# A change to a kernel

A Trainium2 kernel in raw Bass. Each change is traced through the code before it is run; then its result is given, and at the end why.

## The inputs

From the reference program:

~~~python
D_MODEL = 1024
BATCH = 1
SEQ = 1024
DEPTH = 1
MIX_WIDTH = 2 * D_MODEL
HEAD_DIM = 128
GDN_HEADS = 6
MLSTM_HEADS = 6
MEM_HEADS = 4
GDN_W = GDN_HEADS * HEAD_DIM
MLSTM_W = MLSTM_HEADS * HEAD_DIM
MEM_W = MEM_HEADS * HEAD_DIM
N_MEM = 256
CONV_WIDTH = 4
CHUNK = 64
EPS = 1e-6
SPLITS = [GDN_W, GDN_W, GDN_W, GDN_HEADS, GDN_HEADS, GDN_W,
          MLSTM_W, MLSTM_W, MLSTM_W, MLSTM_HEADS, MLSTM_HEADS, MLSTM_W, MLSTM_W,
          MEM_W, MEM_W]
IN_COLS = 4 * GDN_W + 2 * GDN_HEADS + 5 * MLSTM_W + 2 * MLSTM_HEADS + 2 * MEM_W
kernel_name = 'hybrid_gdn_mlstm_memxattn_block'
_drawn_inputs = setup_inputs
def setup_inputs(seed: int = 0) -> dict:
    key = jax.random.key(seed)
    ks = jax.random.split(key, 16)
    f32 = jnp.float32
    nrm = jax.random.normal
    x = nrm(ks[0], (BATCH, SEQ, D_MODEL), f32)
    mem = nrm(ks[1], (BATCH, N_MEM, D_MODEL), f32)
    norm_g = 1.0 + 0.02 * nrm(ks[2], (DEPTH, D_MODEL), f32)
    w_in = nrm(ks[3], (DEPTH, D_MODEL, IN_COLS), f32) * D_MODEL ** -0.5
    conv_w = nrm(ks[4], (DEPTH, CONV_WIDTH, 3 * GDN_W), f32) * CONV_WIDTH ** -0.5
    gdn_a_log = jnp.log(jax.random.uniform(ks[5], (DEPTH, GDN_HEADS), f32, minval=1.0, maxval=16.0))
    dt = jnp.exp(jax.random.uniform(ks[6], (DEPTH, GDN_HEADS), f32,
                                    minval=math_log(1e-3), maxval=math_log(1e-1)))
    gdn_dt_bias = dt + jnp.log(-jnp.expm1(-dt))
    gdn_norm_g = 1.0 + 0.02 * nrm(ks[7], (DEPTH, HEAD_DIM), f32)
    mlstm_i_bias = 0.1 * nrm(ks[8], (DEPTH, MLSTM_HEADS), f32)
    mlstm_f_bias = jax.random.uniform(ks[9], (DEPTH, MLSTM_HEADS), f32, minval=3.0, maxval=6.0)
    mlstm_norm_g = 1.0 + 0.02 * nrm(ks[10], (DEPTH, MLSTM_HEADS, HEAD_DIM), f32)
    mem_norm_g = 1.0 + 0.02 * nrm(ks[11], (DEPTH, D_MODEL), f32)
    w_mem_kv = nrm(ks[12], (DEPTH, D_MODEL, 2 * MEM_W), f32) * D_MODEL ** -0.5
    w_out = nrm(ks[13], (DEPTH, MIX_WIDTH, D_MODEL), f32) * MIX_WIDTH ** -0.5
    final_norm_g = 1.0 + 0.02 * nrm(ks[14], (D_MODEL,), f32)
    return {'x': x, 'mem': mem, 'norm_g': norm_g, 'w_in': w_in, 'conv_w': conv_w,
            'gdn_a_log': gdn_a_log, 'gdn_dt_bias': gdn_dt_bias, 'gdn_norm_g': gdn_norm_g,
            'mlstm_i_bias': mlstm_i_bias, 'mlstm_f_bias': mlstm_f_bias, 'mlstm_norm_g': mlstm_norm_g,
            'mem_norm_g': mem_norm_g, 'w_mem_kv': w_mem_kv, 'w_out': w_out,
            'final_norm_g': final_norm_g}
def setup_inputs(seed=0):
    import zlib
    import numpy as np
    out = dict(_drawn_inputs(seed))
    spreads = {}
    factors = {'norm_g': 2.989,
     'gdn_a_log': 3.04,
     'gdn_norm_g': 136.571,
     'mlstm_i_bias': 64.0,
     'mlstm_norm_g': 149.86,
     'mem_norm_g': 36.602,
     'final_norm_g': 23.864}
    for name, (base, spread) in spreads.items():
        noise = np.random.default_rng([zlib.crc32(name.encode()), seed]).standard_normal(out[name].shape)
        drawn = base * np.exp(spread * noise) if base else spread * noise
        out[name] = __import__('jax').numpy.asarray(drawn.astype(out[name].dtype))
    for name, factor in factors.items():
        out[name] = (out[name] * factor).astype(out[name].dtype)
    return out
~~~

## The kernel

This version passes the check below. Parts that the changes do not touch are left out, as marked.

~~~python
from contextlib import ExitStack
import concourse.bass as bass
import numpy as np
from concourse import mybir
F32 = mybir.dt.float32
F32R = mybir.dt.float32r
ALU = mybir.AluOpType
ACT = mybir.ActivationFunctionType
AX = mybir.AxisListType
P = 128
D_MODEL = 1024
SEQ = 1024
N_MEM = 256
MIX = 2 * D_MODEL
KT = D_MODEL // P
NC = SEQ // P
HALF = 512
GH, MH, XH = 6, 6, 4
HEADS = GH + MH + XH
GW, MW, XW = GH * P, MH * P, XH * P
EPS = 1e-6
SCALE = float(P) ** -0.5
WIDTHS = [GW, GW, GW, GH, GH, GW, MW, MW, MW, MH, MH, MW, MW, XW, XW]
(G_Q, G_K, G_V, G_A, G_B, G_Z, M_Q, M_K, M_V, M_I, M_F, M_O, M_Z, X_Q, X_Z, IN_COLS) = \
    [int(v) for v in np.cumsum([0] + WIDTHS)]
GDN, MLSTM, MEM = range(3)
BLOCKS = {GDN: [G_Q, G_K, G_V, G_Z], MLSTM: [M_Q, M_K, M_V, M_O, M_Z], MEM: [X_Q, X_Z]}
SLOTS = {GDN: [0, 1, 0, 1], MLSTM: [0, 1, 2, 0, 1], MEM: [0, 1]}
TERMS = 3
UNIT = KT * TERMS
LEVELS = 7
R_GA, R_MF, R_GB, R_MI = 0, 32, 64, 96
T_G, T_E, T_F, T_L, T_X, T_NE, NTAB = 0, 1, 2, 3, 4, 5, 6
PAST = 3
def uses(slot, head, block):
    kind, h = head
    n = SLOTS[kind][:block + 1].count(slot)
    if slot == 2:
        return 1 + h + n
    return {GDN: 2 * h, MLSTM: 2 * GH + 2 * h, MEM: 2 * GH + 2 * MH + h}[kind] + n + KV_USES
KV_USES = 4
UNITS = {GDN: 8, MLSTM: 10, MEM: 4}
def units_before(head):
    kind, h = head
    return PRE_UNITS + {GDN: 8 * h, MLSTM: 8 * GH + 10 * h, MEM: 8 * GH + 10 * MH + 4 * h}[kind]
PRE_UNITS = 2 * XH + 2
ALL_UNITS = PRE_UNITS + 8 * GH + 10 * MH + 4 * XH
FILL = {
    GDN: [("decay", 32), ("sums", 44), ("pairs", 8), ("a0", 2)] + [(f"b{l}", 4) for l in range(1, LEVELS)]
         + [(f"t{l}", 4) for l in range(1, LEVELS - 1)]
         + [(f"{s}{c}", n) for c in range(NC) for s, n in (("r", 3), ("y", 2), ("s", 2))] + [("turn", 6)],
    MLSTM: [("v", 16), ("decay", 16), ("pairs", 24), ("k", 16), ("o", 16)]
           + [(f"c{c}", 8) for c in range(NC)] + [("turn", 24)],
    MEM: [("v", 8), ("scores", 8), ("probs", 40), ("out", 24)],
    (MLSTM, MEM): [("v", 8), ("decay", 8), ("pairs", 4), ("k", 4), ("o", 4)] + [(f"c{c}", 5) for c in range(NC)]
                  + [("turn", 24)],
}
def order(kind):
    if kind == GDN:
        s = ["decay", "sums", "pairs", "a0"]
        for l in range(1, LEVELS):
            s += [f"b{l}"] + [f"t{l}"] * (l < LEVELS - 1)
        for c in range(NC):
            s += [f"r{c}", f"y{c}", f"s{c}"]
        return s + ["turn"]
    if kind == MLSTM:
        return ["v", "decay", "pairs", "k", "o"] + [f"c{c}" for c in range(NC)] + ["turn"]
    return ["v", "scores", "probs", "out"]
def plan(kind, nxt):
    total = UNITS[nxt] * UNIT if nxt is not None else 0
    fill, done, out = dict(FILL.get((kind, nxt), FILL[kind])), 0, {}
    for s in order(kind):
        done = min(total, done + fill[s])
        out[s] = done
    out["end"] = total
    return out
class Steps:
    def __init__(self, eng, sem, base=0):
        self.eng, self.sem, self.base, self.n = eng, sem, base, 0
    def done(self, ins):
        self.n += 1
        ins.then_inc(self.sem, 1)
        self.eng.wait_ge(self.sem, self.base + self.n)
def build(nc, x, mem, norm_g, w_in, conv_w, a_log, dt_bias, gdn_g, i_bias, f_bias, mlstm_g,
          mem_g, w_kv, w_out, final_g, out, mixed):
    ctx = ExitStack()
    with ctx:
        place = [16640]
        def sb(name, shape, dt=F32, offset=None):
            size = (4 * int(np.prod(shape[1:])) + 31) // 32 * 32
            if offset is None:
                offset = place[0]
                place[0] += size
            return nc.alloc_sbuf_tensor_at(name, shape, dt, offset=offset)
        def sem(name):
            return ctx.enter_context(nc.semaphore(name))
        def flat(t):
            return t[:, :, :, :].rearrange("p a b c -> p (a b c)")
        def over(ap, n):
            return ap.unsqueeze(2).broadcast_to([P, ap.shape[1], n])
        def each(ap, n):
            return ap.unsqueeze(1).broadcast_to([P, n, ap.shape[1]])
        ident = sb("ident", [P, P])
        upper = sb("upper", [P, P])
        later = sb("later", [P, P])
        ones = sb("ones", [P, P])
# ... lines 107 to 114 left out
        ht = sb("ht", [P, NTAB, NC])
# ... lines 116 to 120 left out
        sm = sb("sm", [P, 12, 16])
# ... lines 122 to 143 left out
        dd = sb("dd", [P, NC, 2, P])
# ... lines 145 to 149 left out
        qk = sb("qk", [P, NC, 2, P])
# ... lines 151 to 156 left out
        fk = sb("fk", [P, NC, P])
# ... lines 158 to 163 left out
        def early(name, shape, dt=F32):
            t = sb(name, shape, dt, offset=spot[0])
            spot[0] += (4 * int(np.prod(shape[1:])) + 31) // 32 * 32
            assert spot[0] <= work_end, name
            return t
# ... lines 169 to 178 left out
        TILE = 4 * D_MODEL
        raw2_at = (raw_at + 8 * (PAST + SEQ) + 31) // 32 * 32
        def tile(name, at, dt=F32R):
            return sb(name, [P, KT, P], dt, offset=at)
        wo_lo = [sb("wo_lo", [P, KT, D_MODEL], F32R, offset=spare_at), xn_lo]
        wo_raw = [sb(f"wo_raw{i}", [P, KT, D_MODEL], offset=at) for i, at in enumerate((spare_at, xn_lo_at))]
        wo_hi = [[sb(f"wo_hi{k}", [P, D_MODEL], F32R, offset=late_at + i * TILE)
                  for k, i in enumerate((2, 5, 8, 0, 1, 3, 4, 6))], [xn_hi[:, k, :] for k in range(KT)]]
        mx_hi = [tile(f"mx_hi{i}", at) for i, at in enumerate((spare_at + 8 * TILE, dd_at, pair_at, raw_at))]
        mx_lo = [tile(f"mx_lo{i}", at) for i, at in enumerate((raw2_at, dd_at + TILE, pair_at + TILE, raw_at + TILE))]
        mx_raw = [tile("mx_raw0", raw2_at + 2 * TILE, F32), vt[:, :].rearrange("p (k t) -> p k t", k=KT)]
        x_t = [sb("x_t0", [P, D_MODEL], offset=raw2_at + TILE), sb("x_t1", [P, D_MODEL], offset=late_at + 7 * TILE)]
        y = [sb("y0", [P, D_MODEL], offset=sz_at), sb("y1", [P, D_MODEL], offset=mix_at)]
        fg_row = sb("fg_row", [P, D_MODEL], offset=kv_at)
        y_sq = sb("y_sq", [P, D_MODEL], offset=kv_at + 4 * D_MODEL)
        ps = nc.alloc_psum_tensor("ps", [P, 8, HALF], F32)
        names = """consts tiny g_zero gw_zero x_loaded0 x_loaded1 x_square x_rstd x_scaled x_turned x_hi
            x_lo rowz_loaded grows gate_act gate_rows gate_turned gate_tab gate_sum gate_exp gate_m
            gate_beta pool_early pool_turn params_turned params_out unit_done unit_out head_done mix_stored
            g_tab g_conv g_silu g_sq g_gu g_ss g_sse g_rk g_w g_decay g_exp g_dd g_kq g_pair g_kt g_fk
            g_vt g_nv g_mt0 g_m0 g_a g_x g_b g_m g_c g_mt g_xz g_ks g_qs g_r g_y g_z g_up g_att g_s
            g_cq g_o g_osq g_oms g_ors g_og g_ot g_dve
            m_tab m_qk m_sig m_gate m_gu m_v m_ve m_decay m_exp m_dd m_pair m_pm m_k m_fk m_o m_sg
            m_up m_s m_qc m_cq m_pv m_nd m_h m_hsq m_ms m_rs m_og m_ot m_dve
            x_kv x_q x_silu x_v x_vm x_sc x_max x_nb x_p x_pn x_pt x_ptc x_o x_dve
            o_load o_load0 o_load1 o_load2 o_load3 o_hi o_lo o_fg o_mx0 o_mx1 o_mhi o_mlo o_x0 o_x1
            o_used o_y o_sq o_ms o_rs o_out o_st0 o_st1 early_dve early_pool early_act""".split()
        S = {n: sem(n) for n in names}
        w_loaded = [sem(f"w_loaded{s}") for s in range(3)]
        w_hi_done = [sem(f"w_hi_done{s}") for s in range(3)]
        w_split = [sem(f"w_split{s}") for s in range(3)]
        w_cols = w_in.rearrange("(k p) n -> p k n", p=P)
        kv_cols = w_kv.rearrange("(k p) n -> p k n", p=P)
        wo_rows = w_out.rearrange("(k p) n -> p k n", p=P)
        mixed_cols = mixed.rearrange("(k p) t -> p k t", p=P)
        def mixed_load(sp, pair, i):
            half = i // 2
            sp.dma_start(mx_raw[i % 2][:, :, :], mixed_cols[:, half * KT:(half + 1) * KT,
                                                           bass.ds(pair * 2 * P + i % 2 * P, P)])\
                .then_inc(S[f"o_mx{i % 2}"], 16)
        TILES = [(mem, 0), (mem, 1)] + [(x, t) for t in range(NC)]
        def halves(t, l):
            v = t[:, :, :].rearrange("p c (n two b) -> p c n two b", two=2, b=1 << l)
            return v[:, :, :, 0, :], v[:, :, :, 1, :]
        def halves_of(t, c, l):
            v = t[:, c, :].rearrange("p (n two b) -> p n two b", two=2, b=1 << l)
            return v[:, :, 0, :], v[:, :, 1, :]
        def x_of(l):
            return xx[0] if l == LEVELS - 1 else xx[1]
        def packed(bank, l):
            return ps[:, bank, :].rearrange("p (c n b) -> p c n b", c=NC, b=1 << l)
# ... lines 230 to 232 left out
            def load(slot, n, src):
                if n is not None:
                    sp.wait_ge(w_split[slot], n)
                sp.dma_start(w_raw[slot][:, :, :], src).then_inc(w_loaded[slot], 16)
            def head_blocks(kind, h):
                for b, (first, slot) in enumerate(zip(BLOCKS[kind], SLOTS[kind])):
                    load(slot, uses(slot, (kind, h), b) - 1,
                         w_cols[:, :, bass.ds(h * P + first, P)])
            def x_tile(i):
                src, t = TILES[i]
                if i >= 2:
                    sp.wait_ge(S["x_scaled"], i - 1)
                sp.dma_start(x_in[:, i % 2, :], src[t * P:(t + 1) * P, :]).then_inc(S[f"x_loaded{i % 2}"], 16)
# ... lines 246 to 299 left out
                def load(i):
                    if ahead:
                        sp.wait_ge(S["o_mlo"], 4 * pair + 3 + i)
                        mixed_load(sp, pair + 1, i)
# ... lines 304 to 317 left out
        def _(pool):
            def split_hi(slot, n, loaded, free):
                pool.wait_ge(w_loaded[slot], loaded)
                if free is not None:
                    pool.wait_ge(S["unit_done"], free)
                plain()
                pool.tensor_copy(w_hi[slot][:, :, :], w_raw[slot][:, :, :]).then_inc(w_hi_done[slot], 1)
            def plain():
                pool.sem_inc(S["pool_turn"], 1)
# ... lines 327 to 360 left out
            def start_split(nxt):
                if nxt is not None and nxt[0] == MLSTM:
                    n = uses(2, nxt, 2)
                    split_hi(2, n, 48 + n * 16, units_before(nxt) - 4)
            def gdn(h, nxt):
                pool.wait_ge(S["g_tab"], h + 1)
                pool.tensor_tensor(gu[:, :, :], each(upper[:, :], NC), over(ht[:, T_G, :], P), ALU.mult)\
                    .then_inc(S["g_gu"], 1)
                start_split(nxt)
                pool.memset(xx[0][:, :, :], 0.0).then_inc(S["g_xz"], 1)
                pool.tensor_copy(minv[:, :, :], each(ident[:, :], NC)).then_inc(S["g_m0"], 1)
                pool.wait_ge(S["g_sse"], h + 1)
                pool.tensor_tensor(sm[:, 1, :], sm[:, 0, :], minus_half[:, :], ALU.pow).then_inc(S["g_rk"], 1)
                pool.wait_ge(S["g_pair"], 4 * h + 4)
                pool.tensor_tensor(minv_t[:, :, :], pair[:, :, 0, :], each(first_t[:, :], NC), ALU.mult)\
                    .then_inc(S["pool_early"], 1)
# ... lines 377 to 398 left out
            def memory(h):
                pool.wait_ge(S["head_done"], h + GH + MH + 1)
                plain()
                pool.tensor_copy(hkv[:, 0, :], kv[:, bass.ds(h, 1), :].rearrange("p a m -> p (a m)"))
                pool.tensor_copy(hkv[:, 1, :], kv[:, bass.ds(h + XH, 1), :].rearrange("p a m -> p (a m)"))\
                    .then_inc(S["x_kv"], 1)
                pool.wait_ge(S["unit_out"], units_before((MEM, h)) + 2)
                plain()
                pool.tensor_copy(vt[:, :], raw[:, 0, PAST:]).then_inc(S["x_q"], 1)
# ... lines 408 to 419 left out
        def _(act):
            def unit_copy(head, u, free):
                act.wait_ge(S["unit_done"], units_before(head) + u + 1)
                b, half = u // 2, u % 2
                if half == 0:
                    free(b)
                act.activation(raw[:, b, PAST + half * HALF:PAST + (half + 1) * HALF], ps[:, half, :], ACT.Copy)\
                    .then_inc(S["unit_out"], 1)
            def advance(nxt, st, upto, free, more=True):
                while (st[0] + 1) * UNIT <= upto:
                    u = st[0]
                    st[0] += 1
                    unit_copy(nxt, u, free)
                    slot = SLOTS[nxt[0]][u // 2]
                    if u % 2 and slot < 2 and more:
                        n = uses(slot, nxt, u // 2) + 1
                        act.wait_ge(w_loaded[slot], 16 * n)
                        act.activation(w_hi[slot][:, :, :], w_raw[slot][:, :, :], ACT.Copy).then_inc(w_hi_done[slot], 1)
            def split_hi(slot, n, loaded, free):
                act.wait_ge(w_loaded[slot], loaded)
                if free is not None:
                    act.wait_ge(S["unit_done"], free)
                act.activation(w_hi[slot][:, :, :], w_raw[slot][:, :, :], ACT.Copy).then_inc(w_hi_done[slot], 1)
            early = Steps(act, S["early_act"])
# ... lines 444 to 485 left out
            st = [0]
            advance((GDN, 0), st, UNITS[GDN] * UNIT, lambda b: None)
            act.wait_ge(S["gate_tab"], 1)
            act.wait_ge(S["gate_turned"], 3)
# ... lines 490 to 493 left out
                .then_inc(S["gate_exp"], 1)
            act.wait_ge(S["gate_sum"], 1)
            act.activation(tab[:, :, T_E:T_L + 1, :].rearrange("p h k c -> p k h c"),
                           ps[:, 7, 0:3 * 96].rearrange("p (k h c) -> p k h c", k=3, h=GH + MH), ACT.Exp)\
                .then_inc(S["gate_exp"], 1)
            dd_spare = flat(dd)[:, SEQ:].rearrange("p (c t) -> p c t", c=NC)
            def squares(ready, base, src, spare, c, out):
                act.wait_ge(ready, base + c + 1)
                act.activation(spare[:, c, :], src[:, c, :], ACT.Square, accum_out=sm[:, 8, c:c + 1]).then_inc(out, 1)
            def gdn(h, nxt):
                cum, st = plan(GDN, nxt and nxt[0]), [0]
                def free(b):
                    if b < 3:
                        act.wait_ge(S["g_conv"], 3 * h + b + 1)
                act.wait_ge(S["head_done"], h + 1)
                for b, (src, dst) in enumerate(((flat(pair)[:, 0:SEQ], qk[:, :, 1, :]), (flat(pair)[:, SEQ:], qk[:, :, 0, :]))):
                    act.wait_ge(S["g_conv"], 3 * h + b + 1)
                    act.activation(dst, src.rearrange("p (c t) -> p c t", c=NC), ACT.Silu).then_inc(S["g_silu"], 1)
                    act.wait_ge(S["g_silu"], 4 * h + b + 1)
                    act.activation(dd[:, :, 1 - b, :], dst, ACT.Square).then_inc(S["g_sq"], 1)
                    advance(nxt, st, min(2 * (b + 1) * UNIT, cum["sums"]), free)
                for half in range(2):
                    act.wait_ge(S["g_decay"], 2 * h + half + 1)
                    act.activation(xx[1][:, 4 * half:4 * half + 4, :],
                                   ps[:, 6 + half, :].rearrange("p (c t) -> p c t", c=4), ACT.Exp)\
                        .then_inc(S["g_exp"], 1)
                act.wait_ge(S["g_conv"], 3 * h + 3)
                act.activation(vt[:, :].rearrange("p (c t) -> p c t", c=NC), nv[:, :, :], ACT.Silu).then_inc(S["g_silu"], 1)
                act.wait_ge(S["unit_out"], units_before((GDN, h)) + 8)
                act.activation(sz[:, :], raw[:, 3, PAST:], ACT.Silu).then_inc(S["g_silu"], 1)
                for l in range(1, LEVELS):
                    advance(nxt, st, cum[f"b{l}"], free)
                for c in range(NC):
                    advance(nxt, st, cum[f"r{c}"], free)
                    if c:
                        act.wait_ge(S["g_qs"], 7 * h + c)
                        if c > 2:
                            act.wait_ge(S["g_o"], 8 * h + c - 1)
                        act.activation(carried[:, c % 2, 0:P], ps[:, 3, 0:P], ACT.Copy, scale=ht[:, T_E, c:c + 1])\
                            .then_inc(S["g_cq"], 1)
                        squares(S["g_o"], 8 * h, gu, xx[0], c - 1, S["g_osq"])
                squares(S["g_o"], 8 * h, gu, xx[0], NC - 1, S["g_osq"])
                advance(nxt, st, cum["end"], free)
                act.wait_ge(S["head_done"], h + 2)
                act.dma_start(mixed[bass.ds(h * P, P), :], mix[:, :]).then_inc(S["mix_stored"], 16)
            def mlstm(h, nxt):
                cum, st = plan(MLSTM, nxt and nxt[0]), [0]
                def free(b):
                    if b < 2:
                        act.wait_ge(S["m_qk"], 2 * h + b + 1)
                    elif b == 2:
                        act.wait_ge(S["m_v"], 2 * h + 2)
                    elif b == 4:
                        act.wait_ge(S["m_gate"], h + 1)
# ... lines 548 to 580 left out
            def weights_hi(k):
                half, i = divmod(k, KT)
                if k == 0:
                    act.wait_ge(S["o_load"], 32)
                if k == 3:
                    act.wait_ge(S["unit_done"], ALL_UNITS)
                if half == 1 and i % 2 == 0:
                    act.wait_ge(S[f"o_load{i // 2}"], 16)
                act.activation(wo_hi[half][i][:, :], wo_raw[half][:, i, :], ACT.Copy).then_inc(S["o_hi"], 1)
            def mixed_hi(pair, i):
                act.wait_ge(S[f"o_mx{i % 2}"], 16 * (2 * pair + i // 2 + 1))
                act.activation(mx_hi[i][:, :, :], mx_raw[i % 2][:, :, :], ACT.Copy).then_inc(S["o_mhi"], 1)
            def memory(h, nxt, more):
                cum, st = plan(MEM, nxt and nxt[0]), [0]
                def free(b):
                    if b == 0:
                        act.wait_ge(S["x_q"], h + 1)
# ... lines 598 to 644 left out
            def out_pair(pair, ahead):
                def split(i):
                    if ahead:
                        act.wait_ge(S["o_used"], 4 * pair + i + 1)
                        mixed_hi(pair + 1, i)
                split(0)
                split(1)
                for r in range(2):
                    act.wait_ge(S["o_y"], 2 * pair + r + 1)
                    act.activation(y_sq[:, :], y[r][:, :], ACT.Square, accum_out=sm[:, 2, 0:1]).then_inc(S["o_sq"], 1)
                    split(2 + r)
            with act.Fori(0, NC // 2 - 1) as pair_n:
# ... lines 657 to 659 left out
        def _(dve):
            def split_lo(slot, n):
                dve.wait_ge(w_hi_done[slot], n)
                dve.tensor_tensor(w_lo[slot][:, :, :], w_raw[slot][:, :, :], w_hi[slot][:, :, :].bitcast(F32),
                                  ALU.subtract).then_inc(w_split[slot], 1)
            def advance(nxt, st, upto, more=True):
                while (st[0] + 1) * UNIT <= upto:
                    u = st[0]
                    st[0] += 1
                    slot = SLOTS[nxt[0]][u // 2]
                    if u % 2 and slot < 2 and more:
                        split_lo(slot, uses(slot, nxt, u // 2) + 1)
# ... lines 672 to 703 left out
            dve.wait_ge(S["gate_act"], 1)
            dve.tensor_scalar(u_row[0:64, :], e_row[0:64, :], 1.0, None, ALU.add).then_inc(S["gate_rows"], 1)
            dve.wait_ge(S["gate_rows"], 1)
            early.done(dve.scalar_tensor_tensor(out=e_row[0:64, :], in0=u_row[0:64, :], scalar=1.0, in1=e_row[0:64, :],
# ... lines 708 to 738 left out
            LAG = 12
            def finish(H, ot, base, gain):
                dve.wait_ge(S["mix_stored"], 16 * (H + 1))
                for half in range(2):
                    cols = slice(half * HALF, (half + 1) * HALF)
                    dve.wait_ge(ot, base + half + 1)
                    if gain is None:
                        ins = dve.tensor_tensor(mix[:, cols], ps[:, 2 + half, :], sz[:, cols], ALU.mult)
                    else:
                        ins = dve.scalar_tensor_tensor(out=mix[:, cols], in0=ps[:, 2 + half, :], scalar=gain,
                                                       in1=sz[:, cols], op0=ALU.mult, op1=ALU.mult)
                ins.then_inc(S["head_done"], 1)
            GDN_STEPS = 18
            def gdn(h, nxt):
                cum, st = plan(GDN, nxt and nxt[0]), [0]
                step = Steps(dve, S["g_dve"], h * GDN_STEPS)
                def mean_square(half):
                    c4 = slice(4 * half, 4 * half + 4)
                    dve.wait_ge(S["g_osq"], 8 * h + 4 * half + 4)
                    step.done(dve.tensor_tensor(sm[:, 9, c4], sm[:, 9, c4], sm[:, 8, c4], ALU.mult))
                    dve.tensor_scalar(sm[:, 5, c4], sm[:, 9, c4], 1.0 / P, EPS, ALU.mult, ALU.add).then_inc(S["g_oms"], 1)
                def normalise(half):
                    c4 = slice(4 * half, 4 * half + 4)
                    dve.wait_ge(S["g_ors"], 2 * h + half + 1)
                    step.done(dve.tensor_tensor(sm[:, 10, c4], sm[:, 6, c4], sm[:, 7, c4], ALU.mult))
                    dve.tensor_tensor(fk[:, c4, :], gu[:, c4, :], over(sm[:, 10, c4], P), ALU.mult).then_inc(S["g_og"], 1)
                dve.wait_ge(S["head_done"], h + 1)
                dve.tensor_copy(ht[:, :, :], tab[:, bass.ds(h, 1), :, :].rearrange("p a k c -> p (a k) c"))\
                    .then_inc(S["g_tab"], 1)
                step.done(dve.tensor_copy(hconv[:, :], params[:, 0:72].rearrange("p (g h) -> p g h", h=GH)[:, :, bass.ds(h, 1)]
                                          .rearrange("p g a -> p (g a)")))
                dve.wait_ge(S["g_tab"], h + 1)
                for b, dst in enumerate((flat(pair)[:, 0:SEQ], flat(pair)[:, SEQ:],
                                         nv[:, :, :].rearrange("p c t -> p (c t)"))):
                    dve.wait_ge(S["unit_out"], units_before((GDN, h)) + 2 * b + 2)
                    step.done(dve.tensor_scalar(dst, raw[:, b, 0:SEQ], hconv[:, b:b + 1], None, ALU.mult))
                    for tap in range(1, 4):
                        ins = dve.scalar_tensor_tensor(out=dst, in0=raw[:, b, tap:tap + SEQ],
                                                       scalar=hconv[:, 3 * tap + b:3 * tap + b + 1], in1=dst,
                                                       op0=ALU.mult, op1=ALU.add)
                        if tap < 3:
                            step.done(ins)
                    ins.then_inc(S["g_conv"], 1)
                if nxt[0] == MLSTM:
                    split_lo(2, uses(2, nxt, 2))
                advance(nxt, st, cum["sums"])
                dve.wait_ge(S["g_ss"], h + 1)
                dve.tensor_scalar(sm[:, 0, :], ps[:, 2, 0:16], EPS, None, ALU.add).then_inc(S["g_sse"], 1)
                for half in range(2):
                    c4 = slice(4 * half, 4 * half + 4)
                    dve.wait_ge(S["g_exp"], 2 * h + half + 1)
                    step.done(dve.tensor_tensor(dd[:, c4, 1, :], xx[1][:, c4, :], each(upper[:, :], 4), ALU.mult))
                dve.wait_ge(S["g_rk"], h + 1)
                root = sm[:, 1, :].rearrange("p (c two) -> p c two", two=2)
                sums = sm[:, 0, :].rearrange("p (c two) -> p c two", two=2)
                dve.tensor_tensor(sm[:, 4, 0:NC], sums[:, :, 0], root[:, :, 0], ALU.mult)
                dve.tensor_scalar(sm[:, 7, 0:NC], root[:, :, 1], SCALE, None, ALU.mult)
                step.done(dve.tensor_tensor(sm[:, 3, 0:NC], root[:, :, 0], root[:, :, 0], ALU.mult))
                dve.tensor_tensor(sm[:, 2, 0:NC], sm[:, 3, 0:NC], ht[:, T_X, :], ALU.mult).then_inc(S["g_w"], 1)
                step.done(dve.tensor_tensor(sm[:, 9, 0:NC], sm[:, 7, 0:NC], sm[:, 7, 0:NC], ALU.mult))
                dve.wait_ge(S["g_w"], h + 1)
                dve.tensor_tensor(dd[:, :, 0, :], dd[:, :, 1, :], over(sm[:, 2, 0:NC], P), ALU.mult).then_inc(S["g_dd"], 1)
                dve.wait_ge(S["g_dd"], h + 1)
                for i in range(4):
                    dve.wait_ge(S["g_kq"], 4 * h + i + 1)
                    dve.tensor_tensor(pair[:, 2 * i:2 * i + 2, :, :].rearrange("p c two t -> p (c two t)"), ps[:, 2 + i, :],
                                      dd[:, 2 * i:2 * i + 2, :, :].rearrange("p c two t -> p (c two t)"), ALU.mult)\
                        .then_inc(S["g_pair"], 1)
                for half in range(2):
                    c4 = slice(4 * half, 4 * half + 4)
                    dve.wait_ge(S["g_kt"], 2 * h + half + 1)
                    dve.tensor_tensor(fk[:, c4, :], ps[:, 6 + half, :].rearrange("p (c t) -> p c t", c=4),
                                      over(ht[:, T_F, c4], P), ALU.mult).then_inc(S["g_fk"], 1)
                for half in range(2):
                    c4 = slice(4 * half, 4 * half + 4)
                    dve.wait_ge(S["g_vt"], 2 * h + half + 1)
                    dve.tensor_tensor(nv[:, c4, :], ps[:, 2 + half, :].rearrange("p (c t) -> p c t", c=4),
                                      over(sm[:, 4, c4], P), ALU.mult).then_inc(S["g_nv"], 1)
                for l in range(LEVELS):
                    if l:
                        advance(nxt, st, cum[f"b{l}"] - LAG)
                    b = 1 << l
                    dve.wait_ge(S["g_a"], 7 * h + l + 1)
                    if l == LEVELS - 1:
                        dve.wait_ge(S["g_xz"], h + 1)
                    x_low = halves(x_of(l), l)[0]
                    mask = level_mask[:, l, :].rearrange("p (n b) -> p n b", b=b).unsqueeze(1)\
                        .broadcast_to([P, NC, 64 // b, b])
                    dve.tensor_tensor(x_low, packed(4, l), mask, ALU.mult).then_inc(S["g_x"], 1)
                    m_low, mt_high = halves(minv, l)[0], halves(minv_t, l)[1]
                    if l == 0:
                        dve.wait_ge(S["g_x"], 7 * h + 1)
                        dve.wait_ge(S["g_m0"], h + 1)
                        dve.tensor_tensor(m_low, x_low, m_low, ALU.add).then_inc(S["g_m"], 1)
                        continue
                    if l < LEVELS - 1:
                        dve.wait_ge(S["g_b"], 5 * h + l)
                        dve.tensor_tensor(m_low, packed(5, l), m_low, ALU.add).then_inc(S["g_m"], 1)
                        dve.wait_ge(S["g_c"], 6 * h + l)
                        turned = ps[:, 6:8, :].rearrange("p a (c n two b) -> p (a c) n two b", c=4, two=2, b=b)
                        dve.tensor_copy(mt_high, turned[:, :, :, 1, :]).then_inc(S["g_mt"], 1)
                        continue
                    dve.wait_ge(S["g_c"], 6 * h + l)
                    dve.tensor_tensor(mt_high, packed(6, l), mt_high, ALU.add).then_inc(S["g_mt"], 1)
                for c in range(NC):
                    advance(nxt, st, cum[f"r{c}"] - LAG)
                    if c:
                        dve.wait_ge(S["g_ks"], 7 * h + c)
                        dve.scalar_tensor_tensor(out=rhs[:, c % 2, :], in0=ps[:, 2, 0:P], scalar=ht[:, T_NE, c:c + 1],
                                                 in1=nv[:, c, :], op0=ALU.mult, op1=ALU.add).then_inc(S["g_r"], 1)
                    dve.wait_ge(S["g_y"], 8 * h + c + 1)
                    dve.tensor_scalar(zed[:, c % 2, :], ps[:, 4, 0:P], sm[:, 2, c:c + 1], None, ALU.mult)\
# ... lines 851 to 875 left out
            MLSTM_STEPS = 12
            def mlstm(h, nxt):
# ... lines 878 to 880 left out
                def gate(half):
                    c4 = slice(4 * half, 4 * half + 4)
                    dve.wait_ge(S["m_nd"], 8 * h + 4 * half + 4)
                    den = num_den[:, c4, P]
                    step.done(dve.scalar_tensor_tensor(out=sm[:, 0, c4], in0=den, scalar=-1.0, in1=den,
                                                       op0=ALU.mult, op1=ALU.max))
                    dve.wait_ge(S["m_sg"], 2 * h + 2)
                    for c in range(4 * half, 4 * half + 4):
                        dve.tensor_tensor(nv[:, c, :], num_den[:, c, 0:P], sg[:, c, :], ALU.mult).then_inc(S["m_h"], 1)
                    step.done(dve.tensor_tensor(sm[:, 1, c4], sm[:, 0, c4], hguard[:, c4], ALU.max))
                    step.done(dve.reciprocal(sm[:, 7, c4], sm[:, 1, c4]))
                    step.done(dve.tensor_tensor(sm[:, 9, c4], sm[:, 7, c4], sm[:, 7, c4], ALU.mult))
                def mean_square(half):
                    c4 = slice(4 * half, 4 * half + 4)
                    dve.wait_ge(S["m_hsq"], 8 * h + 4 * half + 4)
                    step.done(dve.tensor_tensor(sm[:, 9, c4], sm[:, 9, c4], sm[:, 8, c4], ALU.mult))
                    dve.tensor_scalar(sm[:, 5, c4], sm[:, 9, c4], 1.0 / P, EPS, ALU.mult, ALU.add).then_inc(S["m_ms"], 1)
                def normalise(half):
                    c4 = slice(4 * half, 4 * half + 4)
                    dve.wait_ge(S["m_rs"], 2 * h + half + 1)
                    step.done(dve.tensor_tensor(sm[:, 10, c4], sm[:, 6, c4], sm[:, 7, c4], ALU.mult))
                    dve.tensor_tensor(fk[:, c4, :], nv[:, c4, :], over(sm[:, 10, c4], P), ALU.mult).then_inc(S["m_og"], 1)
                dve.wait_ge(S["head_done"], h + GH + 1)
                dve.tensor_copy(hguard[:, :], guard[:, bass.ds(h, 1), :].rearrange("p a c -> p (a c)"))
# ... lines 905 to 908 left out
                for half in range(2):
                    c4 = slice(4 * half, 4 * half + 4)
                    dve.wait_ge(S["m_v"], 2 * h + half + 1)
                    dve.tensor_tensor(v_ext[:, c4, 0:P], ps[:, 2 + half, :].rearrange("p (c t) -> p c t", c=4),
                                      over(ht[:, T_X, c4], P), ALU.mult).then_inc(S["m_ve"], 1)
                dve.tensor_copy(v_ext[:, :, P], ht[:, T_X, :]).then_inc(S["m_ve"], 1)
                if nxt[0] == MLSTM:
                    split_lo(2, uses(2, nxt, 2))
                advance(nxt, st, cum["pairs"] - LAG)
                dve.wait_ge(S["m_dd"], h + 1)
                for half in range(2):
                    dve.wait_ge(S["m_pair"], 2 * h + half + 1)
                    dve.tensor_tensor(flat(pair)[:, half * HALF:(half + 1) * HALF], ps[:, 4 + half, :],
                                      flat(dd)[:, half * HALF:(half + 1) * HALF], ALU.mult).then_inc(S["m_pm"], 1)
                for half in range(2):
                    c4 = slice(4 * half, 4 * half + 4)
                    dve.wait_ge(S["m_k"], 2 * h + half + 1)
                    dve.tensor_tensor(fk[:, c4, :], ps[:, 6 + half, :].rearrange("p (c t) -> p c t", c=4),
                                      over(ht[:, T_F, c4], P), ALU.mult).then_inc(S["m_fk"], 1)
                for c in range(NC):
                    advance(nxt, st, cum[f"c{c}"] - LAG)
# ... lines 930 to 956 left out
            MEM_STEPS = 5
            def weights_lo(k):
                half, i = divmod(k, KT)
                dve.wait_ge(S["o_hi"], k + 1)
                dve.tensor_tensor(wo_lo[half][:, i, :], wo_raw[half][:, i, :],
                                  wo_hi[half][i][:, :].bitcast(F32), ALU.subtract).then_inc(S["o_lo"], 1)
            def mixed_lo(pair, i):
                dve.wait_ge(S["o_mhi"], 4 * pair + i + 1)
                dve.tensor_tensor(mx_lo[i][:, :, :], mx_raw[i % 2][:, :, :], mx_hi[i][:, :, :].bitcast(F32),
                                  ALU.subtract).then_inc(S["o_mlo"], 1)
            def memory(h, nxt, more):
# ... lines 968 to 984 left out
                probs = flat(dd).rearrange("p (c m) -> p c m", c=NC)
                dve.tensor_tensor(probs, probs, over(sm[:, 3, 0:NC], N_MEM), ALU.mult).then_inc(S["x_pn"], 1)
                assert step.n == MEM_STEPS, step.n
                if nxt is None:
# ... lines 989 to 1012 left out
            def out_pair(pair, first, ahead):
                def split(i):
                    if ahead:
                        mixed_lo(pair + 1, i)
                split(0)
                split(1)
                for r in range(2):
# ... lines 1020 to 1025 left out
                    dve.tensor_tensor(y[r][:, :], ps[:, 4 * r:4 * r + 2, :].rearrange("p a n -> p (a n)"), x_t[r][:, :],
                                      ALU.add).then_inc(S["o_y"], 1)
                    dve.wait_ge(S["o_sq"], 2 * pair + r + 1)
                    dve.tensor_scalar(sm[:, 0, 0:1], sm[:, 2, 0:1], 1.0 / D_MODEL, EPS, ALU.mult, ALU.add)\
# ... lines 1030 to 1039 left out
        def _(pe):
            def products(slot, xh, xl, cols, k, term):
                w = (w_hi, w_hi, w_lo)[term][slot]
                v = (xh, xl, xh)[term]
                return w[:, k, :], v[:, k, cols]
            def project(nxt, st, upto):
                kind = nxt[0]
                while st[0] < upto:
                    u, i = divmod(st[0], UNIT)
                    st[0] += 1
                    slot, half = SLOTS[kind][u // 2], u % 2
                    if i == 0:
                        if half == 0:
                            pe.wait_ge(w_split[slot], uses(slot, nxt, u // 2))
                        pe.wait_ge(S["unit_out"], units_before(nxt) + u - 1)
                    k, term = divmod(i, TERMS)
                    w, v = products(slot, xn_hi, xn_lo, slice(half * HALF, (half + 1) * HALF), k, term)
                    mm = pe.matmul(ps[:, half, :], w, v, start=(i == 0), stop=(i == UNIT - 1))
                    if i == UNIT - 1:
                        mm.then_inc(S["unit_done"], 1)
# ... lines 1060 to 1088 left out
            pe.wait_ge(S["rowz_loaded"], 96)
            pe.transpose(ps[:, 7, 0:79], param_rows[0:79, :], ident[0:79, 0:79]).then_inc(S["params_turned"], 1)
            project((GDN, 0), [0], UNITS[GDN] * UNIT)
            pe.wait_ge(S["gate_rows"], 2)
            for half in range(2):
                for c in range(4 * half, 4 * half + 4):
                    mm = pe.transpose(ps[:, 4 + half, (c % 4) * P:(c % 4 + 1) * P], rows[:, c * P:(c + 1) * P], ident[:, :])
                mm.then_inc(S["gate_turned"], 1)
            for c in range(NC):
                mm = pe.transpose(ps[:, 6, c * 32:(c + 1) * 32], m_row[32:64, 1 + c * P:1 + (c + 1) * P], ident[32:64, 32:64])
            mm.then_inc(S["gate_turned"], 1)
            pe.wait_ge(S["gate_tab"], 1)
            pe.wait_ge(S["params_out"], 1)
            for i, lhs in enumerate((upper, later, ones)):
                mm = pe.matmul(ps[:, 7, i * 96:(i + 1) * 96], lhs[:, :], tab[:, :, T_G, :], start=(i == 0), stop=(i == 2),
                               skip_group_check=True)
            mm.then_inc(S["gate_sum"], 1)
            def decay(gu_ready, out):
                pe.wait_ge(*gu_ready)
                for half in range(2):
                    pe.matmul(ps[:, 6 + half, :], later[:, :],
                              gu[:, 4 * half:4 * half + 4, :].rearrange("p c t -> p (c t)"), start=True, stop=True)\
                        .then_inc(out, 1)
            def turn(og, h, ot):
                for half in range(2):
                    pe.wait_ge(og, 2 * h + half + 1)
                    for c in range(4 * half, 4 * half + 4):
                        mm = pe.transpose(ps[:, 2 + half, (c % 4) * P:(c % 4 + 1) * P], fk[:, c, :], ident[:, :])
                    mm.then_inc(ot, 1)
            def gdn(h, nxt):
                cum, st = plan(GDN, nxt and nxt[0]), [0]
                sq = dd
                project(nxt, st, cum["decay"])
                decay((S["g_gu"], h + 1), S["g_decay"])
                project(nxt, st, cum["sums"])
                pe.wait_ge(S["g_sq"], 2 * h + 2)
                for c in range(NC):
                    for r in range(2):
                        mm = pe.matmul(ps[:, 2, 2 * c + r:2 * c + r + 1], sq[:, c, r, :], ones[:, 0:1],
                                       start=(c == 0 and r == 0), stop=(c == NC - 1 and r == 1), skip_group_check=True)
                mm.then_inc(S["g_ss"], 1)
                project(nxt, st, cum["pairs"])
                pe.wait_ge(S["g_sse"], h + 1)
                for i in range(4):
                    for c in (2 * i, 2 * i + 1):
                        mm = pe.matmul(ps[:, 2 + i, (c % 2) * 2 * P:(c % 2 + 1) * 2 * P], qk[:, c, 0, :],
                                       qk[:, c, :, :].rearrange("p two t -> p (two t)"), start=(c % 2 == 0), stop=(c % 2 == 1),
                                       skip_group_check=True)
                    mm.then_inc(S["g_kq"], 1)
                for half in range(2):
                    pe.wait_ge(S["g_exp"], 2 * h + half + 1)
                    for c in range(4 * half, 4 * half + 4):
                        mm = pe.transpose(ps[:, 6 + half, (c % 4) * P:(c % 4 + 1) * P], qk[:, c, 0, :], ident[:, :])
                    mm.then_inc(S["g_kt"], 1)
                pe.wait_ge(S["g_silu"], 4 * h + 3)
                for half in range(2):
                    pe.wait_ge(S["g_pair"], 4 * h + half + 1)
                    for c in range(4 * half, 4 * half + 4):
                        mm = pe.transpose(ps[:, 2 + half, (c % 4) * P:(c % 4 + 1) * P], vt[:, c * P:(c + 1) * P], ident[:, :])
                    mm.then_inc(S["g_vt"], 1)
                project(nxt, st, cum["a0"])
                for l in range(LEVELS):
                    if l == 0:
                        pe.wait_ge(S["g_pair"], 4 * h + 4)
                    else:
                        pe.wait_ge(S["g_m"], 6 * h + l)
                    for c in range(NC):
                        low = (ident[:, :].rearrange("p (n two b) -> p n two b", two=2, b=1)[:, :, 0, :] if l == 0
                               else halves_of(minv, c, l)[0])
                        mm = pe.matmul(ps[:, 4, c * 64:(c + 1) * 64], pair[:, c, 0, :], low,
                                       start=(c == 0), stop=(c == NC - 1), skip_group_check=True)
                    mm.then_inc(S["g_a"], 1)
                    if l == 0:
                        continue
                    project(nxt, st, cum[f"b{l}"])
                    pe.wait_ge(S["g_x"], 7 * h + l + 1)
                    if l == 1:
                        pe.wait_ge(S["g_mt0"], h + 1)
                        pe.wait_ge(S["g_fk"], 2 * h + 2)
                    else:
                        pe.wait_ge(S["g_mt"], 6 * h + l - 1)
                    if l < LEVELS - 1:
                        for c in range(NC):
                            mm = pe.matmul(ps[:, 5, c * 64:(c + 1) * 64], minv_t[:, c, :], halves_of(x_of(l), c, l)[0],
                                           start=(c == 0), stop=(c == NC - 1), skip_group_check=True)
                        mm.then_inc(S["g_b"], 1)
                        project(nxt, st, cum[f"t{l}"])
# ... lines 1176 to 1184 left out
                for c in range(NC):
                    project(nxt, st, cum[f"r{c}"])
                    if c:
                        pe.wait_ge(S["g_s"], 7 * h + c)
                        pe.matmul(ps[:, 2, 0:P], qk[:, c, 0, :], state[:, 0:P], start=True, stop=True).then_inc(S["g_ks"], 1)
                        if c > 1:
                            pe.wait_ge(S["g_cq"], 7 * h + c - 1)
                        pe.matmul(ps[:, 3, 0:P], qk[:, c, 1, :], state[:, 0:P], start=True, stop=True).then_inc(S["g_qs"], 1)
                    project(nxt, st, cum[f"y{c}"])
                    if c == 0:
# ... lines 1195 to 1198 left out
                    pe.matmul(ps[:, 4, 0:P], minv_t[:, c, :], nv[:, 0, :] if c == 0 else rhs[:, c % 2, :],
                              start=True, stop=True).then_inc(S["g_y"], 1)
                    project(nxt, st, cum[f"s{c}"])
                    pe.wait_ge(S["g_z"], 8 * h + c + 1)
                    if c < NC - 1:
                        pe.matmul(ps[:, 5, 0:P], fk[:, c, :], zed[:, c % 2, :], start=True, stop=True).then_inc(S["g_up"], 1)
                    if c >= 2:
                        pe.wait_ge(S["g_o"], 8 * h + c - 1)
# ... lines 1207 to 1211 left out
            def mlstm(h, nxt):
# ... lines 1213 to 1243 left out
                for c in range(NC):
# ... lines 1245 to 1261 left out
                    pe.matmul(ps[:, 6 + c % 2, 0:P + 1], flat(pair)[:, c * P:(c + 1) * P], v_ext[:, c, :],
                              start=True, stop=True).then_inc(S["m_pv"], 1)
                project(nxt, st, cum["turn"])
                turn(S["m_og"], h, S["m_ot"])
                project(nxt, st, cum["end"])
            def out_products(i, k_tiles):
                r, half = i % 2, i // 2
                for k in k_tiles:
                    for cols in range(2):
                        for term in range(TERMS):
                            w = (mx_hi, mx_hi, mx_lo)[term][i][:, k, :]
                            v = wo_lo[half][:, k, :] if term == 1 else wo_hi[half][k]
                            v = v[:, cols * HALF:(cols + 1) * HALF]
                            mm = pe.matmul(ps[:, 4 * r + cols, :], w, v, start=(half == 0 and k == 0 and term == 0),
                                           stop=(half == 1 and k == KT - 1 and term == TERMS - 1))
                    if k == KT - 1:
                        mm.then_inc(S["o_used"], 1)
            def first_tile(a, b):
                if a == 0:
                    pe.wait_ge(S["o_mlo"], 1)
                    pe.wait_ge(S["unit_out"], ALL_UNITS)
                for k in range(a, b):
                    pe.wait_ge(S["o_lo"], k + 1)
                    out_products(0, [k])
# ... lines 1286 to 1352 left out
_INS = ["x", "mem", "norm_g", "w_in", "conv_w", "gdn_a_log", "gdn_dt_bias", "gdn_norm_g", "mlstm_i_bias",
        "mlstm_f_bias", "mlstm_norm_g", "mem_norm_g", "w_mem_kv", "w_out", "final_norm_g"]
def kernel(**inputs):
# ... lines 1356 to 1359 left out
    for name in _INS:
        a = np.ascontiguousarray(inputs[name])
        arrays[f"in_{name}"] = a
        ap = nc.dram_tensor(f"in_{name}", a.shape, F32, kind="ExternalInput").ap()
        args.append(ap if name == "final_norm_g" else ap[0])
    out = nc.dram_tensor("out_0", (1, SEQ, D_MODEL), F32, kind="ExternalOutput").ap()[0]
    mixed = nc.dram_tensor("mixed", (MIX, SEQ), F32, kind="Internal").ap()
# ... lines 1367 to 1370 left out
~~~

## The check

Each version is built for the chip and then run in the instruction-level simulator with its race detector on. The run must end, and the outputs must be finite and agree with the reference within bounds. A version can fail by a data race, a semaphore race, a deadlock, NaN or inf, wrong values, a read of memory that it has not written, or a refusal by the build. The simulator fills memory that was never written with NaN and refuses most reads of bytes that still belong to an earlier tile.

## Change 1, to the kernel above

~~~diff
--- before.py
+++ after.py
@@ -46,7 +46,7 @@
 PRE_UNITS = 2 * XH + 2
 ALL_UNITS = PRE_UNITS + 8 * GH + 10 * MH + 4 * XH
 FILL = {
-    GDN: [("decay", 32), ("sums", 44), ("pairs", 8), ("a0", 2)] + [(f"b{l}", 4) for l in range(1, LEVELS)]
+    GDN: [("decay", 30), ("sums", 6), ("keys", 20), ("pairs", 30), ("a0", 2)] + [(f"b{l}", 4) for l in range(1, LEVELS)]
          + [(f"t{l}", 4) for l in range(1, LEVELS - 1)]
          + [(f"{s}{c}", n) for c in range(NC) for s, n in (("r", 3), ("y", 2), ("s", 2))] + [("turn", 6)],
     MLSTM: [("v", 16), ("decay", 16), ("pairs", 24), ("k", 16), ("o", 16)]
@@ -57,7 +57,7 @@
 }
 def order(kind):
     if kind == GDN:
-        s = ["decay", "sums", "pairs", "a0"]
+        s = ["decay", "sums", "keys", "pairs", "a0"]
         for l in range(1, LEVELS):
             s += [f"b{l}"] + [f"t{l}"] * (l < LEVELS - 1)
         for c in range(NC):
@@ -195,7 +195,7 @@
         names = """consts tiny g_zero gw_zero x_loaded0 x_loaded1 x_square x_rstd x_scaled x_turned x_hi
             x_lo rowz_loaded grows gate_act gate_rows gate_turned gate_tab gate_sum gate_exp gate_m
             gate_beta pool_early pool_turn params_turned params_out unit_done unit_out head_done mix_stored
-            g_tab g_conv g_silu g_sq g_gu g_ss g_sse g_rk g_w g_decay g_exp g_dd g_kq g_pair g_kt g_fk
+            g_tab g_conv g_silu g_sq g_gu g_sse g_rk g_w g_decay g_exp g_dd g_kq g_pair g_qt g_kt g_fk
             g_vt g_nv g_mt0 g_m0 g_a g_x g_b g_m g_c g_mt g_xz g_ks g_qs g_r g_y g_z g_up g_att g_s
             g_cq g_o g_osq g_oms g_ors g_og g_ot g_dve
             m_tab m_qk m_sig m_gate m_gu m_v m_ve m_decay m_exp m_dd m_pair m_pm m_k m_fk m_o m_sg
@@ -509,9 +509,12 @@
                 for b, (src, dst) in enumerate(((flat(pair)[:, 0:SEQ], qk[:, :, 1, :]), (flat(pair)[:, SEQ:], qk[:, :, 0, :]))):
                     act.wait_ge(S["g_conv"], 3 * h + b + 1)
                     act.activation(dst, src.rearrange("p (c t) -> p c t", c=NC), ACT.Silu).then_inc(S["g_silu"], 1)
-                    act.wait_ge(S["g_silu"], 4 * h + b + 1)
-                    act.activation(dd[:, :, 1 - b, :], dst, ACT.Square).then_inc(S["g_sq"], 1)
-                    advance(nxt, st, min(2 * (b + 1) * UNIT, cum["sums"]), free)
+                    advance(nxt, st, min(2 * (b + 1) * UNIT, cum["sums" if b == 0 else "keys"]), free)
+                for b, turned in enumerate(("g_qt", "g_kt")):
+                    for c in range(NC):
+                        act.wait_ge(S[turned], 2 * h + c // 4 + 1)
+                        act.activation(dd[:, c, 1 - b, :], ps[:, 2 + 2 * b + c // 4, (c % 4) * P:(c % 4 + 1) * P],
+                                       ACT.Square, accum_out=sm[:, 0, 2 * c + 1 - b:2 * c + 2 - b]).then_inc(S["g_sq"], 1)
                 for half in range(2):
                     act.wait_ge(S["g_decay"], 2 * h + half + 1)
                     act.activation(xx[1][:, 4 * half:4 * half + 4, :],
@@ -782,8 +785,13 @@
                 if nxt[0] == MLSTM:
                     split_lo(2, uses(2, nxt, 2))
                 advance(nxt, st, cum["sums"])
-                dve.wait_ge(S["g_ss"], h + 1)
-                dve.tensor_scalar(sm[:, 0, :], ps[:, 2, 0:16], EPS, None, ALU.add).then_inc(S["g_sse"], 1)
+                for half in range(2):
+                    c4 = slice(4 * half, 4 * half + 4)
+                    dve.wait_ge(S["g_kt"], 2 * h + half + 1)
+                    dve.tensor_tensor(fk[:, c4, :], ps[:, 4 + half, :].rearrange("p (c t) -> p c t", c=4),
+                                      over(ht[:, T_F, c4], P), ALU.mult).then_inc(S["g_fk"], 1)
+                dve.wait_ge(S["g_sq"], 2 * NC * (h + 1))
+                dve.tensor_scalar(sm[:, 0, :], sm[:, 0, :], EPS, None, ALU.add).then_inc(S["g_sse"], 1)
                 for half in range(2):
                     c4 = slice(4 * half, 4 * half + 4)
                     dve.wait_ge(S["g_exp"], 2 * h + half + 1)
@@ -804,11 +812,6 @@
                     dve.tensor_tensor(pair[:, 2 * i:2 * i + 2, :, :].rearrange("p c two t -> p (c two t)"), ps[:, 2 + i, :],
                                       dd[:, 2 * i:2 * i + 2, :, :].rearrange("p c two t -> p (c two t)"), ALU.mult)\
                         .then_inc(S["g_pair"], 1)
-                for half in range(2):
-                    c4 = slice(4 * half, 4 * half + 4)
-                    dve.wait_ge(S["g_kt"], 2 * h + half + 1)
-                    dve.tensor_tensor(fk[:, c4, :], ps[:, 6 + half, :].rearrange("p (c t) -> p c t", c=4),
-                                      over(ht[:, T_F, c4], P), ALU.mult).then_inc(S["g_fk"], 1)
                 for half in range(2):
                     c4 = slice(4 * half, 4 * half + 4)
                     dve.wait_ge(S["g_vt"], 2 * h + half + 1)
@@ -1121,25 +1124,24 @@
                 project(nxt, st, cum["decay"])
                 decay((S["g_gu"], h + 1), S["g_decay"])
                 project(nxt, st, cum["sums"])
-                pe.wait_ge(S["g_sq"], 2 * h + 2)
-                for c in range(NC):
-                    for r in range(2):
-                        mm = pe.matmul(ps[:, 2, 2 * c + r:2 * c + r + 1], sq[:, c, r, :], ones[:, 0:1],
-                                       start=(c == 0 and r == 0), stop=(c == NC - 1 and r == 1), skip_group_check=True)
-                mm.then_inc(S["g_ss"], 1)
+                for r, turned in ((1, "g_qt"), (0, "g_kt")):
+                    pe.wait_ge(S["g_silu"], 4 * h + 2 - r)
+                    for half in range(2):
+                        for c in range(4 * half, 4 * half + 4):
+                            mm = pe.transpose(ps[:, 4 - 2 * r + half, (c % 4) * P:(c % 4 + 1) * P], qk[:, c, r, :],
+                                              ident[:, :])
+                        mm.then_inc(S[turned], 1)
+                    if r:
+                        project(nxt, st, cum["keys"])
                 project(nxt, st, cum["pairs"])
                 pe.wait_ge(S["g_sse"], h + 1)
+                pe.wait_ge(S["g_fk"], 2 * h + 2)
                 for i in range(4):
                     for c in (2 * i, 2 * i + 1):
                         mm = pe.matmul(ps[:, 2 + i, (c % 2) * 2 * P:(c % 2 + 1) * 2 * P], qk[:, c, 0, :],
                                        qk[:, c, :, :].rearrange("p two t -> p (two t)"), start=(c % 2 == 0), stop=(c % 2 == 1),
                                        skip_group_check=True)
                     mm.then_inc(S["g_kq"], 1)
-                for half in range(2):
-                    pe.wait_ge(S["g_exp"], 2 * h + half + 1)
-                    for c in range(4 * half, 4 * half + 4):
-                        mm = pe.transpose(ps[:, 6 + half, (c % 4) * P:(c % 4 + 1) * P], qk[:, c, 0, :], ident[:, :])
-                    mm.then_inc(S["g_kt"], 1)
                 pe.wait_ge(S["g_silu"], 4 * h + 3)
                 for half in range(2):
                     pe.wait_ge(S["g_pair"], 4 * h + half + 1)
~~~

### Trace

1. Hunks in order.
- FILL/order: GDN gains stage "keys". Cumulative counts are decay 30, sums 36, keys 56, pairs 86 (before: 32, 76, 84), a0 88.
- names: `g_ss` is removed and `g_qt` added.
- ACT gdn: the Square of `qk` into `dd` goes. Sixteen Squares read `ps[:, 2 + 2*b + c//4]`, write `dd[:, c, 1-b, :]`, accumulate into `sm[:, 0, ...]` and increment `g_sq`.
- DVE gdn: the `fk` multiply moves up and reads banks 4 and 5. The EPS add runs in place on `sm[:, 0, :]` after `g_sq >= 16(h+1)`.
- DVE: the old `fk` block (banks 6, 7) is removed.
- PE gdn: the ones-matmuls are replaced by transposes of q (r=1) and k (r=0). A `g_fk` wait is added before the pair matmuls. The old k transposes and their `g_exp` wait are removed.

2. Bank indices. PE writes `ps[:, 4 - 2 * r + half]`: r=1 gives banks 2 and 3 (`g_qt`), r=0 gives banks 4 and 5 (`g_kt`). ACT reads `2 + 2 * b + c // 4`: b=0 banks 2, 3; b=1 banks 4, 5. The accumulator column `2*c + 1 - b` puts q at odd and k at even columns, matching the old `2 * c + r` with `sq[:, c, r]`. After the transpose, tokens lie on partitions, so the free-axis sum is the per-token norm, as the old matmul output gave. The waits `g_silu >= 4h + 2 - r` give 4h+1 for q (first Silu) and 4h+2 for k (second). Indices agree.

3. Counts. `g_qt` and `g_kt` each rise by 2 per head; ACT waits for `2h + c//4 + 1`: 1, 2 at h=0, and 11, 12 at h=5. `g_sq` rises by 16 per head against `2 * NC * (h + 1)`: 16, then 96 at h=5. `g_fk` still rises by 2 per head. Each semaphore has one incrementing engine in the printed lines, so there is no mixed count.

4. Can the new schedule deadlock? UNIT = 24.
- PE projects to 30: unit 0, then 6 matmuls of unit 1 after `unit_out >= base + 0`, met by the previous head's copies.
- It projects to 36 and waits for `g_silu` 4h+1, which ACT gives first.
- ACT b=0 advances to min(48, 36) = 36 and copies unit 0, needing `unit_done` base+1 and `g_conv` 3h+1, both available.
- PE projects to 56: unit 1 ends at 48; unit 2 waits for `unit_out >= base + 1`, which the unit 0 copy gives. Its `w_split` for block 1 came from the previous head's last `advance`, as before.
- ACT b=1 does the k Silu, then advances to min(96, 56) = 56, copies unit 1 and produces `w_hi` for slot 0.
- PE projects to 86: unit 3 at 72 waits for base+2, met by the unit 1 copy. Unit 4 starts at 96, beyond 86.
- DVE `advance(nxt, st, cum["sums"])` with 36 handles only u=0, so the split for u=1 is deferred to `advance(cum["b1"] - LAG)`. b1 = 92, so 80 covers u=1 and u=2. PE first needs that split at unit 4 (96 > b1, count 97 onward). For an MLSTM successor unit 4 is slot 2, split early. DVE reaches the l=1 advance needing from PE nothing later than `g_a` 7h+1, posted at count 88.
No cycle appears.

5. Who reads banks 4 and 5 after `g_kt`? PE posts `g_kt` = 2h+1 when bank 4 is complete.
- DVE: `dve.wait_ge(S["g_kt"], 2 * h + half + 1)` then `dve.tensor_tensor(fk[:, c4, :], ps[:, 4 + half, :]...` reads all 128 partitions of bank 4.
- ACT: `act.wait_ge(S[turned], 2 * h + c // 4 + 1)` then the Square on `ps[:, 4 + c // 4, (c % 4) * P:...]`, also all 128 partitions of bank 4.
Both are released by the same increment. Does anything order the two readers? ACT's waits before its b=1 Squares are `head_done`, `g_conv`, `unit_done`, `w_loaded`, `g_qt` and `g_kt`. Of these, DVE's `g_conv` increments come before the `fk` block in DVE's stream, so none covers the `fk` read. DVE's only wait on ACT's Squares, `dve.wait_ge(S["g_sq"], 2 * NC * (h + 1))`, stands after the `fk` loop. The new `g_fk` wait sits on PE only. So at h=0, ScalarE reads bank 4 (c=0..3) and bank 5 (c=4..7) with no order against VectorE's reads of the same banks and quadrants.

6. Is read against read harmful? The Trainium skill, "PSUM — Partial Sum Buffer", states that two engines on one bank and quadrant at once raise a collision error, reads against reads included, whether or not the columns differ, and that colliding readers mostly get wrong data. In the old code the k-transposed banks 6 and 7 had DVE as sole reader once ACT's Exp was done, which the removed `pe.wait_ge(S["g_exp"], ...)` ensured. The change creates an unordered ACT/DVE pair on banks 4 and 5, in the dependency graph of every GDN head, whatever the timing.

7. PE's later writes to banks 2 to 5. The pair matmuls wait for `g_sse` h+1, which follows `g_sq` 16(h+1), so all ACT reads are complete, and for `g_fk` 2h+2, so DVE's reads are complete. This side is closed by those two waits.

8. PE's new transposes against earlier readers. `g_silu` 4h+1 follows ACT's `head_done >= h + 1`, which DVE's `finish` posts after reading banks 2 and 3 of the previous head. At h=0 the gate's readers of banks 4 and 5 are covered through `decay`'s `g_gu` wait, which follows `g_tab` and the copy of `tab`; part of those lines is left out.

9. The removed `g_exp` wait. Banks 6 and 7 are next written by PE in the level loop. PE waits for `g_pair`, which follows DVE's `g_exp` waits, so ACT's Exp reads are finished by then.

10. SBUF. ACT writes `dd` and `sm[:, 0]`; DVE writes `dd[:, c4, 1, :]` after its `g_sq` wait, so those writes are ordered. All 16 columns of `sm[:, 0]` are written by `accum_out` before the in-place add. The previous head's readers of `sm[:, 0]` precede `head_done`. `fk` was last read by the previous head's turn transposes, which `finish` waits for through `ot`. Square from PSUM with `accum_out` into SBUF is a legal ScalarE operand set, since that engine reads PSUM and the output is fp32.

11. Weighing. Indices, counts, values and progress all close. The one open fault is step 5: ScalarE's Squares and VectorE's `fk` multiply read PSUM banks 4 and 5 on the same semaphore value with no edge between them, first at head 0. The remaining doubt is whether the detector flags two readers; if it did not, the values would be right. The forecast is a PSUM bank conflict reported as a data race.

Verdict before the run: it fails with a data race (chance of passing: 20 in 100).

### Result

The version failed with a data race.

~~~text
PsumBankConflict: PSUM bank conflict (core 0): Activation READ(ps) and the earlier DVE READ(ps) both use PSUM bank 4, partitions 0-31, and nothing orders them: the earlier instruction is DVE instruction #82 and engine Activation is only synchronized with DVE instructions through #77.
Prior Instruction I-1859 : DVE TensorTensor wait:S[g_kt]>=R[DVE_tmp_1856] out=[dt.float32@fk_98_set:[[1024, 128], [1, 512]]] in=[dt.float32@ps_set+2048:[[4096, 128], [1, 512]], dt.float32@ht_61_set+16:[[48, 128], [1, 4], [0, 128]]] op=AluOpType.mult  update:S[g_fk]++1
Current Instruction I-871 : ACT Activation wait:S[g_kt]>=R[Activation_tmp_850] out=[dt.float32@dd_89_set:[[2048, 128], [1, 128]], dt.float32@sm_67_set:[[192, 128], [1, 1]]] in=[dt.float32@ps_set+2048:[[4096, 128], [1, 128]], 0, 1, 0] func=ActivationFunctionType.Square  update:S[g_sq]++1
~~~

## Trying a fix

Step 5 found it: DVE's TensorTensor into `fk` and ACT's Square both read bank 4 after `g_kt`, while ACT is ordered only through DVE #77, before #82. Making each key Square wait for its half's `g_fk` orders both banks.

~~~diff
--- before.py
+++ after.py
@@ -514,4 +514,6 @@
                     for c in range(NC):
                         act.wait_ge(S[turned], 2 * h + c // 4 + 1)
+                        if b:
+                            act.wait_ge(S["g_fk"], 2 * h + c // 4 + 1)
                         act.activation(dd[:, c, 1 - b, :], ps[:, 2 + 2 * b + c // 4, (c % 4) * P:(c % 4 + 1) * P],
                                        ACT.Square, accum_out=sm[:, 0, 2 * c + 1 - b:2 * c + 2 - b]).then_inc(S["g_sq"], 1)
~~~

`g_fk` rises twice per head, once per bank, so 2h+1 covers bank 4 and 2h+2 covers bank 5. DVE reaches both multiplies without needing a Square, since its `g_sq` wait comes later, so no cycle arises. PE already waits for both readers before reusing the banks. The remaining risk is a fault the first one hid, such as an earlier `fk` or bank 4 write meeting left-out early code. Chance of passing: 85 in 100.

The patched version passed the check.

The run confirms that ordering each key Square after its half's `g_fk` is enough in the simulator; the patched version was not run on a chip. It cures the fault. ACT may still square bank 4 while DVE multiplies bank 5; given up is the overlap of the two readers within one bank. The `g_kt` wait before it is now implied by `g_fk`. The feared fault in left-out early code did not appear.

## Why change 1 failed

The deciding rule comes from the Trainium skill, "PSUM — Partial Sum Buffer": two engines must not use one bank and quadrant at once, even as two readers. That page reports an error status and mostly wrong read data on trn2, so the fault is real on a chip whenever the reads overlap. Before the change the Squares read `qk` in SBUF, so ScalarE never shared the transposed keys with VectorE.

The trace in hindsight. Step 5 decided it, and step 6 supplied the rule; both hold. The result settles the doubt of step 11: the detector flags two unordered readers of one bank. Step 8 rested partly on left-out gate lines for h=0, and step 4 on left-out lines for the end of the previous head; the patched version keeps those transposes and `FILL` counts and passes, so both conclusions hold in the simulator. The trace named no second fault, and the run showed none.

To carry over. When a change lets a second engine read or write a PSUM bank and quadrant that another engine uses (here ScalarE beside VectorE, both reading), check that waits order the two accesses, directly or through other engines; both waiting on the same producer increment does not order them.
